# A change to a kernel

A Trainium2 kernel in raw Bass. Each change is traced through the code before it is run; then its result is given, and at the end why.

## The inputs

From the reference program:

~~~python
D_MODEL = 1024
BATCH = 1
SEQ = 256
DEPTH = 1
D_CONV = 512
CONV_GROUPS = 8
CONV_WIDTH = 3
HG_HEADS = 4
HG_KD = 128
HG_VD = 128
D_HG = HG_HEADS * HG_KD
D_MIX = D_CONV + D_HG
D_IN = 3 * D_CONV + 4 * D_HG
CHUNK = 32
PEER_HEADS = 8
N_KEYS = 128
N_EXPERTS = N_KEYS * N_KEYS
D_QUERY = 256
HALF_Q = D_QUERY // 2
PEER_TOPK = 16
TOKEN_BLOCK = 128
EPS = 1e-6
N_META = 16
GRID_W = 64
NA_WIN_ROWS = 8
NA_WIN_COLS = 16
NA_HEADS = 8
NA_HEAD_DIM = 64
NA_WIDTH = NA_HEADS * NA_HEAD_DIM
GLA_HEADS = 4
GLA_DK = 64
GLA_DV = 128
GLA_KW = GLA_HEADS * GLA_DK
GLA_VW = GLA_HEADS * GLA_DV
GLA_GATE_RANK = 16
GLA_GATE_TAU = 16.0
GLA_CHUNK = 64
MIX_WIDTH = NA_WIDTH + GLA_VW
IN_COLS = 3 * NA_WIDTH + 2 * GLA_KW + 2 * GLA_VW + 2 * GLA_GATE_RANK
D_FF = 2816
CONV_W = 3
RMS_EPS = 1e-6
_drawn_inputs = setup_inputs
def setup_inputs(seed=0):
    out = dict(first_inputs(seed))
    for name, value in second_inputs(seed + 1).items():
        if name != "x":
            out[name + "_2"] = value
    return out
def setup_inputs(seed=0):
    import zlib
    import numpy as np
    out = dict(_drawn_inputs(seed))
    spreads = {}
    factors = {'hg_lb_logits': 3.21, 'ffn_conv_b_2': 3.546}
    for name, (base, spread) in spreads.items():
        noise = np.random.default_rng([zlib.crc32(name.encode()), seed]).standard_normal(out[name].shape)
        drawn = base * np.exp(spread * noise) if base else spread * noise
        out[name] = __import__('jax').numpy.asarray(drawn.astype(out[name].dtype))
    for name, factor in factors.items():
        out[name] = (out[name] * factor).astype(out[name].dtype)
    return out
~~~

## The kernel

This version passes the check below. Parts that the changes do not touch are left out, as marked.

~~~python
import itertools
from contextlib import ExitStack
import numpy as np
import concourse.bass as bass
from concourse import mybir
ALU = mybir.AluOpType
ACT = mybir.ActivationFunctionType
AX = mybir.AxisListType
F32 = mybir.dt.float32
F32R = mybir.dt.float32r
U32 = mybir.dt.uint32
P = 128
# ... lines 13 to 74 left out
def build(nc, xT, metaT, vec, keysT, rpb, w_in, w_out, wq, u_tab, v_tab, w_in2, up_f, up_b, w_o2,
          w_ff1, w_ff2, out):
    ctx = ExitStack()
    with ctx:
# ... lines 79 to 96 left out
        arena = deck.enter_context(nc.sbuf_tensor("arena", [P, LOW], F32))
# ... lines 98 to 102 left out
        deck.close()
        UH, UL = (sb(n, [P, 8, LF], F32R) for n in ("uh", "ul"))
        YH, YL = (sb(n, [P, 22, T], F32R) for n in ("yh", "yl"))
        WH2, WL2 = (sb(n, [P, 4, 1024], F32R) for n in ("wh", "wl"))
        left = sb("left", [P, 3872])
        ps = [ctx.enter_context(nc.psum_tensor(f"ps{i}", [P, 512], F32)) for i in range(8)]
        bank = Psum(ps)
        def V(name, i, n=1):
            return vecs[:, VEC[name] + i:VEC[name] + i + n]
        def cutter(at, end):
            place = [at]
            def take(n):
                a = place[0]
                place[0] += n
                assert place[0] <= end, place[0]
                return arena[:, a:a + n]
            return take
        KEY = arena[:, 0:2048].rearrange("p (g n) -> p g n", g=16)
        MIX = eight(arena[:, 2176:4224])
        SQF = arena[:, 4224:6272]
        SQ = eight(SQF)
        XT = eight(arena[:, 6528:8576])
        RS = arena[:, 8576:9600]
        U = arena[:, 9600:10632].rearrange("p (k t) -> p k t", k=4)
        DEC = arena[:, 10632:10664]
        lbt = arena[:, 10664:10688]
        mx, e0, e1, lb, omlb, t4 = (lbt[:, 4 * i:4 * i + 4] for i in range(6))
        XG = eight(arena[:, 10880:12928])
        RS1, RSQ = arena[:, 6272:6528], MIX[:, 7, :]
        RC1, RC2 = arena[:, 10688:10690], arena[:, 10690:10692]
        take = cutter(12928, LOW)
        CC, CB, Q, KH, GG, VN, SG, E1, E2, E3, KN, AT = (take(1024) for _ in range(12))
        QD, KD, KE, OT = four(Q), four(E2), four(E3), four(KH)
        VN3, KN3 = (x.rearrange("p (i n) -> p i n", i=2) for x in (VN, KN))
        AT3 = AT.rearrange("p (i h c) -> p i h c", i=2, h=4)
        ST = [SQF[:, 512 * i:512 * i + 512] for i in range(2)]
        g3 = GG.rearrange("p (n c) -> p n c", c=32)
        bi = bias.rearrange("p (g t) -> p g t", g=16)
        take = cutter(2176, LOW)
        QT = take(4096).rearrange("p (g t) -> p g t", g=16)
        H0 = arena[:, 4352:6528].rearrange("p (k t) -> p k t", k=8)
        take = cutter(6528, LOW)
        take(2048)
        X1A, H2A = take(1024), take(1024)
        take = cutter(10880, LOW)
        take(2048)
        X1B, H2B = take(1024), take(1024)
        X1N, H2N = (X1A, X1B), (H2A, H2B)
        SC = [take(2048) for _ in HALVES]
        TV16 = take(512)
        TVs = [TV16[:, 32 * h:32 * h + 32] for h in range(16)]
        RSU = TV16[:, 0:L]
        TIs = [take(32) for _ in range(4)]
        CVs = [take(16) for _ in range(16)]
        AI, BI, EX, EY = ([take(16) for _ in range(4)] for _ in range(4))
        GT, AA, WW = ([take(128) for _ in HALVES] for _ in range(3))
        SM = take(64)
        GM, GE, EPS2 = SM[:, 24:32], SM[:, 32:40], SM[:, 40:41]
        DG = [take(128) for _ in range(4)]
        gbuf = [take(1024) for _ in range(3)]
# ... lines 163 to 169 stand in the diff
        NG = len(gbuf)
        UT = eight(arena[:, 0:8 * L])
        MX = eight(arena[:, 2176:4352])
        parts = [(arena, 6528, LOW), (high, 8192, 12288)]
        def take2(n):
            t, a, end = parts[0]
            if a + n > end:
                parts.pop(0)
                t, a, end = parts[0]
            assert a + n <= end
            parts[0] = (t, a + n, end)
            return t[:, a:a + n]
        NQ, NKT, NV, GQK = (four(take2(4 * L)) for _ in range(4))
        WR = eight(arena[:, 6528:6528 + 8 * L])
        GV, GS = (four(take2(4 * L)) for _ in range(2))
        ZT = take2(L)[0:32, :]
        LA, PR, EB = (take2(4 * L) for _ in range(3))
        TOT, DC = (take2(20).rearrange("p (j n) -> p j n", n=5) for _ in range(2))
        VNA, VGL, KEN = (take2(3 * 512).rearrange("p (i n) -> p i n", i=3) for _ in range(3))
        AM = take2(128)
        AG2 = (take2(512), take2(512))
        SSB = [take2(128) for _ in range(16)]
        RS2 = take2(L)
        PM = take2(128)
        PT = [take2(384)]
        PP = take2(8 * L)
        PT += [take2(384) for _ in HALVES]
        PT0 = take2(128)
        SQN, RN = four(KEN.rearrange("p i n -> p (i n)")[:, 0:4 * L]), RS2
        MS = take2(96)
        AGF = NV.rearrange("p k t -> p (k t)")
        AG = (AGF[:, 0:512], AGF[:, 512:1024])
        EA, RG = PP[:, 0:4 * L], PP[:, 4 * L:8 * L]
        SQG = LA
        la4, pr4, eb4, ea4, sqg4, rg4 = (four(x) for x in (LA, PR, EB, EA, SQG, RG))
        OG = GV
        SQ3 = eight(PP)
        P3s = [PM[0:16, 0:128].rearrange("p (h t) -> p h t", h=8)]
        P3s += [bi.rearrange("p (h i) t -> p i h t", i=2)[:, i, :, :] for i in HALVES]
        H1, U3 = eight(bias[:, 0:8 * LF]), eight(bias[:, 8 * LF:16 * LF])
        WRF, SQ3F, UTF, H0F = (x[:, :, F0:L] for x in (WR, SQ3, UT, H0))
        CV2 = [left[:, T * i:T * i + T] for i in range(4)]
        YT = [left[:, 1024 + T * i:1024 + T * i + T] for i in HALVES]
        SQ5 = eight(left[:, 1536:1536 + 8 * LF])
        RS4 = left[:, 3600:3600 + LF]
        H1N = left[:, 1536:3584].rearrange("p (i d) -> p i d", i=2)
        GROW = bias[:, 8 * LF:8 * LF + 1024]
        DGN = [bias[:, 8 * LF + 1024 + 128 * k:8 * LF + 1152 + 128 * k] for k in range(8)]
        ZG = [[bias[:, 8 * LF + 1024 + 512 * i:8 * LF + 1536 + 512 * i] for i in HALVES],
              [left[:, 512 + 512 * i:1024 + 512 * i] for i in HALVES]]
        JUNK = left[:, 0:512]
        SS, BS, RZ = left[:, 3860:3864], left[:, 3864:3866], left[:, 3866:3868]
        def cols(w, n0, n1):
            return [(0, w.rearrange("(k p) n -> p k n", p=P)[:, 0:NK, n0:n1])]
        chunks = [cols(w_in, 512 * j, 512 * j + 512) for j in (3, 4, 5, 6, 0, 1, 2)]
        chunks[0] = [(128, cols(w_in, 1664, 2048)[0][1])]
        chunks += [cols(w_out, 512 * j, 512 * j + 512) for j in range(2)]
        chunks += [cols(wq, 512 * j, 512 * j + 512) for j in range(4)]
        chunks += [cols(w_in2, 512 * j, 512 * j + 512) for j in range(4)]
        chunks.append(cols(w_in2, 3072, 3104))
# ... lines 230 to 317 left out
        wq_t = steps("wq_pe", WQ)
        wq_a = steps("wq_act", WQ)
# ... lines 320 to 331 left out
        PICKS, LAG = 256, 20
        ON_DVE = range(236, 256, 2)
        ON_PE = [m for m in range(PICKS) if m not in ON_DVE]
        PE_AT = {m: n for n, m in enumerate(ON_PE)}
        GATHERS = []
        for k in range(PICKS + LAG):
            GATHERS += ([("u", k)] if k < PICKS else []) + ([("v", k - LAG)] if k >= LAG else [])
        BUFFER, FORMER, LANDS, users = [], [], [], [[] for _ in gbuf]
        for g in range(len(GATHERS)):
            if g < WIDER:
                b = g % EARLY
            elif g < WIDEST:
                b = (EARLY + g - WIDER) % LATER
            else:
                b = (LATER + g - WIDEST) % NG
# ... lines 347 to 351 left out
        dot = steps("dot", list(range(PICKS)))
# ... lines 353 to 453 left out
            for j in R4:
                bank.add(("u", j), u_v[j])
                yield
            for j in R4:
                bank.add(("cb", j), cb_v[j, 4])
                if j >= 2:
                    bank.add(("cn", j - 2), cn_a[j - 2, "ln"])
                yield
        def plan_recurrence():
            for x in ("kn", "at"):
                for i in HALVES:
                    bank.add((x, i), r_a[x, i])
                    yield
            for i in HALVES:
                bank.add(("o", i), r_a["ot", i], hold=True)
            for n in range(7):
                bank.add(("s", n), r_v[n, 0 if n == 0 else 3])
                yield
            for i in HALVES:
                bank.release(("o", i))
            yield
            for i in HALVES:
                bank.add(("hsum", i), r_a["ln", i])
            yield
        def weave(conv, rec):
            for n in range(12):
                if n == 2:
                    next(rec, None)
                next(conv, None)
                for _ in range(2 if n < 2 else 1):
                    next(rec, None)
            for _ in rec:
                pass
            for _ in conv:
                pass
        weave(plan_conv(), plan_recurrence())
        bank.add(("cn", 2), cn_a[2, "ln"])
        for k in R8:
            bank.add(("x1", 0, k), x1_v[k])
            if k == 1:
                bank.add(("cn", 3), cn_a[3, "ln"])
        def turns(c):
            return TURNS[0:2] if c == 0 else TURNS[2:6] if c == 2 else TURNS[6:8]
        for part in HALVES:
            for j in (2 * part, 2 * part + 1):
                bank.add(("wq", 0, j, 0), wq_a[0, j, 0])
            bank.add(("sc", 0, 0, part), sc_a[0, 0, part])
            if part == 0:
                bank.add(("n2", 0), n2_rs[0, "ln"])
        for x in turns(0):
            bank.add(("turn", x), turn_a[x])
        for j in R4:
            bank.add(("wq", 1, j, 0), wq_a[1, j, 0])
        bank.add(("sc", 0, 1), sc_a[0, 1])
        for k in R8:
            bank.add(("x1", 1, k), xt_a[k])
        def query_turns(k, half_tile, root, tile, score, turned):
            if 10 <= k < 14:
                half_tile(0, k - 10)
            elif k == 14:
# ... lines 514 to 521 stand in the diff
            elif k == 33:
                score(1, 0)
# ... lines 524 to 533 stand in the diff
        def plan_root():
            bank.add(("n2", 1), n2_rs[1, "ln"])
        def plan_tile(c, j):
            bank.add(("wq", c, j), wq_a[c, j])
        def plan_score(i, c):
            bank.add(("sc", i, c), sc_a[i, c])
        def plan_turned(c):
            for x in turns(c):
                bank.add(("turn", x), turn_a[x])
        def plan_join(i):
            yield
            yield
# ... lines 546 to 555 stand in the diff
                    for c in (1, 0):
                        bank.add(("jr", i, c), jn_v[i]["t", 4 * c + 3])
                    yield
        def picks(turn, join):
            first = join(0)
            for k in range(PICKS + LAG):
                turn(k)
                if k > 128 + LAG and k % 4 == 3:
                    next(first, None)
            for _ in first:
                pass
            for _ in join(1):
                pass
        def plan_turn(k):
            query_turns(k, plan_half, plan_root, plan_tile, plan_score, plan_turned)
            m = k - LAG
            if m in (0, 128):
                for half in HALVES:
                    bank.add(("pay", m // 128, half), jn_v[m // 128]["p%d" % half], hold=True)
            if m in (128, 255):
                for half in HALVES:
                    bank.release(("pay", m // 255, half))
        picks(plan_turn, plan_join)
        def plan_linear():
            bank.add("z", lin_v["z"])
            yield
            def gates():
                for j in R4:
                    bank.add(("dk", j), dk_v["b", j])
                yield
                yield
                yield
                yield
            gate = gates()
            for x in ("gv", "gs"):
                for j in R4:
                    bank.add((x, j), lin_v[x, j])
                    next(gate, None)
                    yield
            for x in ("gl", "ke"):
                for i in range(3):
                    bank.add((x, i), nt_a[x][i])
                    yield
            for i, d in ID:
                for hh in HALVES:
                    bank.add(("am", i, d, hh), am_a[i, d, hh])
                yield
            for x in SDP:
                bank.add(("st",) + x, st_v[x + (1,)])
                yield
            for pair in HALVES:
                for h in (2 * pair, 2 * pair + 1):
                    bank.add(("og", h), og_a[h], hold=True)
                yield
                yield
                for h in (2 * pair, 2 * pair + 1):
                    bank.release(("og", h))
            yield
            for h in R4:
                bank.add(("osum", h), og_a[h, "ln"])
# ... lines 616 to 679 left out
        for n, (c, _, _, last) in enumerate(jobs2):
            if last:
                freed[c] = f_lo[n]
        def gathered(kind, k):
            g = GATHER_AT[kind, k]
            return gbuf[BUFFER[g]], (l_g[BUFFER[g]], LANDS[g])
# ... lines 686 to 695 left out
        def split_high(e, n, jobs, wh, wl, made, used):
# ... lines 697 to 701 left out
            elif n == 1 or jobs[n - 1][0] != jobs[n][0]:
# ... lines 703 to 753 left out
        def _(e):
# ... lines 755 to 781 left out
            e.wait_ge(*gathered("v", PICKS - 1)[1])
# ... lines 783 to 797 left out
        def _(e):
# ... lines 799 to 913 left out
            def scores(i, c, part=None):
                where = (i, c) if part is None else (i, c, part)
                b = fresh(e, ("sc",) + where)
                for n, g in enumerate(R4 if part is None else (2 * part, 2 * part + 1)):
                    if c < 2:
                        e.wait_ge(*wq_a[c, g, i])
                    elif i == 0:
# ... lines 921 to 923 left out
                m.then_inc(*sc_t.by(where))
            def turned(c):
                if c == 2:
                    e.wait_ge(*xt_a[7])
                for x in turns(c):
                    src, i, h = (XG if x[0] == "h2" else XT), x[1], x[2]
                    b = fresh(e, ("turn", x))
                    for k in R4:
                        m = flip128(e, b[:, 128 * k:128 * k + 128], src[:, 4 * h + k, 128 * i:128 * i + 128])
                    m.then_inc(*turn_t.by(x))
            def half_tile(c, j, i=1):
                b = fresh(e, ("wq", c, j, i))
                if j == 0 and i == 0:
                    e.wait_ge(*landed[9 + c])
                for k in R8:
                    if c == j == 0:
                        e.wait_ge(*xg_a[i, k])
                    m = e.matmul(b[:, 0:128], slot(9 + c)[:, k, 128 * j:128 * j + 128], XG[:, k, 128 * i:128 * i + 128],
                                 start=(k == 0), stop=(k == 7))
                m.then_inc(*wq_t.by((c, j, i)))
            def token_sums(i):
                b = fresh(e, ("n2", i))
                e.wait_ge(*n2_sq[i, 7])
                for k in R8:
                    m = e.matmul(b[:, 0:1], SQ[:, k, 128 * i:128 * i + 128], one[:, 0:1], start=(k == 0), stop=(k == 7))
                m.then_inc(*n2_t.by(i))
            for part in HALVES:
                for j in (2 * part, 2 * part + 1):
                    half_tile(0, j, 0)
                if part == 0:
                    e.wait_ge(*KEY_IN)
                scores(0, 0, part)
                if part == 0:
                    token_sums(0)
            turned(0)
            for j in R4:
                half_tile(1, j, 0)
            scores(0, 1)
            for j in R8:
                x1_tile(1, j, MORDER)
            def query_root():
                token_sums(1)
            def query_tile(c, j):
                e.wait_ge(*landed[9 + c])
                b, rows = fresh(e, ("wq", c, j)), rows_of(9 + c)
                for k in R8:
                    w = rows[k // 4][:, k % 4, :] if len(rows) == 2 else rows[0][:, k, :]
                    m = e.matmul(b[:, 0:T], w[:, 128 * j:128 * j + 128], XG[:, k, :], start=(k == 0), stop=(k == 7))
                m.then_inc(*wq_t.by((c, j)))
            def join(i):
                x, v, a, t = X1N[i], jn_v[i], jn_a[i], jn_t[i]
                c0, c1 = SPAN[i]
                def turned_rows(name, step, c, ready):
                    b = fresh(e, (name, i, c))
                    e.wait_ge(*ready)
                    for k in R4:
                        m = flip128(e, b[:, 128 * k:128 * k + 128], x[:, 512 * c + 128 * k:512 * c + 128 * k + 128])
                    m.then_inc(*t.by((step, c)))
                yield
                yield
# ... lines 984 to 989 stand in the diff
                        e.wait_ge(*landed[13 + q])
                    for k in JROWS:
                        if n == 0:
                            e.wait_ge(*(v if k < 4 else a)["u", k])
                        m = e.matmul(b[:, 0:c1 - c0], slot(13 + q)[:, k, 128 * j:128 * j + 128], UT[:, k, c0:c1],
                                     start=(k == JROWS[0]), stop=(k == JROWS[-1]))
# ... lines 996 to 1001 stand in the diff
                        e.matmul(b[:, 0:c1 - c0], one[:, :], sq[:, 0, :], start=True, stop=True).then_inc(*njs[i].sum.by(0))
                        yield
                    if n == 5:
                        for c in (1, 0):
                            turned_rows("jr", "r", c, v["xn"])
                        yield
            def turn(k):
                query_turns(k, half_tile, query_root, query_tile, scores, turned)
                m = k - LAG
                if m < 0 or m in ON_DVE:
                    return
                i, col = m // 128, m % 128
                src, here = gathered("v", m)
                pay = [fresh(e, ("pay", i, h)) if col == 0 else bank["pay", i, h] for h in HALVES]
                e.wait_ge(*dg_a[m])
                e.wait_ge(*here)
                for half in (HALVES if m < PICKS - 1 else (0,)):
                    mm = e.matmul(pay[half][:, :], DG[PE_AT[m] % 4], src[:, 512 * half:512 * half + 512],
                                  start=(col == 0), stop=(m in (127, ON_PE[-2] if half else ON_PE[-1])))
                mm.then_inc(*pay_t.by(m))
            picks(turn, join)
            def natural(x, src, dst):
                for i, (t0, n) in enumerate(KEYS if x == "na" else TT):
                    b = fresh(e, (x, i))
                    for j in R4:
                        m = flip128(e, b[0:n, 128 * j:128 * j + 128], src[:, j, t0:t0 + n])
                    m.then_inc(*nt_t[x].by(i))
                    yield
            def linear():
                e.wait_ge(*landed[17])
                fp32_tile(e, fresh(e, "z"), slot(17), 0, 32, UT, L, lin_t.by("z"))
                yield
                def gates():
                    e.wait_ge(*lin_v["z"])
                    e.wait_ge(*UP_IN)
                    for j in R4:
                        b = fresh(e, ("dk", j))
                        e.matmul(b[:, 0:L], upz[:, 128 * j:128 * j + 128], ZT, start=True, stop=True).then_inc(*dk_t.by(j))
                    yield
                    yield
                    yield
                    yield
                gate = gates()
                for c, x in enumerate(("gv", "gs")):
                    e.wait_ge(*landed[18 + c])
                    for j in R4:
                        fp32_tile(e, fresh(e, (x, j)), slot(18 + c), j, P, UT, L, lin_t.by((x, j)))
                        next(gate, None)
                        yield
                e.wait_ge(*lin_v["gv", 3])
                yield from natural("gl", GV, VGL)
                e.wait_ge(*dk_v["e_", 1])
                yield from natural("ke", eb4, KEN)
                for i, d in ID:
                    t0, n = TT[i]
                    for hh in HALVES:
                        b = fresh(e, ("am", i, d, hh))
                        r = slice(64 * hh, 64 * hh + 64)
                        for h in (hh, hh + 2):
                            j, o = 2 * d + h // 2, n * (h // 2)
# ... lines 1062 to 1233 left out
        def _(e):
# ... lines 1235 to 1355 left out
                e.activation(E1, E1, ACT.Exp, scale=-0.5).then_inc(*r_a.by("exp"))
                yield
            weave(conv(), recurrence())
            def gained(i, k):
                tk = slice(128 * i, 128 * i + 128)
                if i:
                    e.wait_ge(*x1_t[1, k])
                    src = bank["x1", 1, k][:, 0:128]
                else:
                    e.wait_ge(*x1_v[k])
                    src = XT[:, k, tk]
                copy(XG[:, k, tk], src, xg_a.by((i, k)), V("norm_ffn", k))
                e.activation(SQ[:, k, tk], src, ACT.Square).then_inc(*n2_sq.by((i, k)))
                if i:
                    copy(XT[:, k, tk], src, xt_a.by(k))
            def token_root(i):
                r = RC2[:, i:i + 1]
                e.wait_ge(*n2_t[i])
                e.activation(r, bank["n2", i][:, 0:1], ACT.Ln, bias=eps[:, 0:1], scale=1.0 / D).then_inc(*n2_rs.by((i, "ln")))
                e.wait_ge(*n2_rs[i, "ln"])
                e.activation(r, r, ACT.Exp, scale=-0.5).then_inc(*n2_rs.by((i, "exp")))
            for k in R8:
                gained(0, k)
            def score(i, c):
                e.wait_ge(*sc_t[i, c])
                copy(SC[i][:, 512 * c:512 * c + 512], bank["sc", i, c][:, :], sc_a.by((i, c)))
            def turned(c):
                for x in turns(c):
                    dst, i, h = (H2N if x[0] == "h2" else X1N)[x[1]], x[1], x[2]
                    if x == ("h2", 1, 0):
                        e.wait_ge(*n2_rs[1, "exp"])
                    e.wait_ge(*turn_t[x])
                    copy(dst[:, 512 * h:512 * h + 512], bank["turn", x][:, :], turn_a.by(x),
                         RC2[:, i:i + 1] if x[0] == "h2" else 1.0)
            for part in HALVES:
                for j in (2 * part, 2 * part + 1):
                    e.wait_ge(*wq_t[0, j, 0])
                    copy(QT0[:, j, :], bank["wq", 0, j, 0][:, 0:128], wq_a.by((0, j, 0)))
                e.wait_ge(*sc_t[0, 0, part])
                copy(SC[0][:, 256 * part:256 * part + 256], bank["sc", 0, 0, part][:, 0:256], sc_a.by((0, 0, part)))
                if part == 0:
                    token_root(0)
            e.wait_ge(*n2_rs[0, "exp"])
            turned(0)
            def half_tile(c, j, i=1):
                e.wait_ge(*wq_t[c, j, i])
                copy(QT[:, 4 * c + j, 128:256] if i else QT0[:, 4 * c + j, :], bank["wq", c, j, i][:, 0:128],
                     wq_a.by((c, j, i)))
            for j in R4:
                half_tile(1, j, 0)
            score(0, 1)
            for k in R8:
                gained(1, k)
            def query_root():
                token_root(1)
            def query_tile(c, j):
                e.wait_ge(*wq_t[c, j])
                copy(QT[:, 4 * c + j, :], bank["wq", c, j][:, 0:T], wq_a.by((c, j)))
            def join(i):
                x, v, a, t = X1N[i], jn_v[i], jn_a[i], jn_t[i]
# ... lines 1416 to 1429 stand in the diff
                        e.activation(sq[:, k, 0:16], H0[:, k, 0:16], ACT.Square).then_inc(*a.by(("ms", k)))
                for k in JROWS:
                    if k == 0:
# ... lines 1433 to 1442 stand in the diff
                    e.activation(RSU[:, 0:16], b[:, 0:16], ACT.Ln, bias=eps[:, 0:1], scale=1.0 / D).then_inc(*rs.by("meta ln"))
                    e.wait_ge(*rs["meta ln"])
                e.wait_ge(*jn_v[0]["tiny"])
                e.activation(RSU[:, c0 + 16 * (1 - i):c1], b[:, 16 * (1 - i):], ACT.Ln, bias=EPS2,
                             scale=1.0 / D).then_inc(*rs.by("ln"))
                e.wait_ge(*rs["ln"])
                e.activation(RSU[:, c0:c1], RSU[:, c0:c1], ACT.Exp, scale=-0.5).then_inc(*rs.by("exp"))
                e.wait_ge(*v["p0"])
                e.activation(SC[i][:, 0:1024], x, ACT.Square, accum_out=ss).then_inc(*a.by("sq"))
                e.wait_ge(*a["sq"])
                e.activation(ss, ss, ACT.Ln, bias=eps[:, 0:1], scale=1.0 / D).then_inc(*a.by("ln"))
                e.wait_ge(*a["ln"])
                e.activation(ss, ss, ACT.Exp, scale=-0.5).then_inc(*a.by("exp"))
# ... lines 1456 to 1462 stand in the diff
                    e.activation(aa, aa, ACT.Gelu).then_inc(*gel.by(h))
                    exp_and_log()
                if k % 16 == 9 and k < PICKS:
                    h = k // 16
                    gt = GT[h // 8][:, 16 * (h % 8):16 * (h % 8) + 16]
                    e.wait_ge(*sel[h, "g0"])
                    e.activation(gt, gt, ACT.Exp).then_inc(*sel_a.by(h))
                m = k - LAG
                if m < 0:
                    query_turns(k, half_tile, query_root, query_tile, score, turned)
                if m < 0 or m in ON_DVE:
                    return
                n = PE_AT[m]
                e.wait_ge(*wgt[m // 16])
# ... lines 1477 to 1484 stand in the diff
            def natural(x, dst):
                for i, (t0, n) in enumerate(KEYS if x == "na" else TT):
                    e.wait_ge(*nt_t[x][i])
                    copy(dst[0:n, i, :], bank[x, i][0:n, :], nt_a[x].by(i))
                    yield
            def linear():
                yield
                def gates():
                    yield
                    e.wait_ge(*dk_v["abs"])
                    e.activation(EB, EB, ACT.Exp, scale=-1.0).then_inc(*dk_a.by("exp"))
                    e.wait_ge(*dk_a["exp"])
                    e.activation(EB, EB, ACT.Ln, bias=1.0).then_inc(*dk_a.by("ln"))
                    e.wait_ge(*dk_v["t1"])
                    e.activation(DC, TOT, ACT.Exp).then_inc(*dk_a.by("dc"))
                    yield
                    yield
                    e.wait_ge(*dk_v["a3"])
                    e.activation(EA, PR, ACT.Exp).then_inc(*dk_a.by("ea"))
                    e.activation(PR, PR, ACT.Exp, scale=-1.0).then_inc(*dk_a.by("ei"))
                    e.activation(EB, EB, ACT.Exp).then_inc(*dk_a.by("eb"))
                    yield
                gate = gates()
                for _ in range(8):
                    next(gate, None)
                    yield
                e.wait_ge(*lin_v["gs", 3])
                yield from natural("gl", VGL)
                yield from natural("ke", KEN)
                for i, d in ID:
                    n = TT[i][1]
                    dst = AM[0:16, 64 * d:64 * d + 64] if i == 0 else (AG, AG2)[i - 1][d]
                    if (i, d) == (1, 0):
                        e.wait_ge(*nt_t["na"][2])
                    for hh in HALVES:
                        e.wait_ge(*am_t[i, d, hh])
                        copy(dst.rearrange("p (a b c) -> p b a c", a=2, b=2)[:, hh, :, :],
                             bank["am", i, d, hh][0:n, 0:2 * n].rearrange("p (a c) -> p a c", a=2), am_a.by((i, d, hh)))
                    yield
                e.wait_ge(*dk_v["e_", 1])
                e.wait_ge(*lin_v["gs", 3])
                e.activation(sqg4, GS, ACT.Exp, scale=-1.0).then_inc(*gs_a.by("e"))
                def silu():
                    for h in R4:
                        x = sqg4[:, h, :]
                        if h == 0:
                            e.wait_ge(*gs_a["e"])
                        e.activation(x, x, ACT.Ln, bias=1.0).then_inc(*gs_a.by((h, "ln")))
                        e.wait_ge(*gs_a[h, "ln"])
                        e.activation(x, x, ACT.Exp, scale=-1.0).then_inc(*gs_a.by((h, "exp")))
                        yield
                gate = silu()
                for n, _ in enumerate(SDP):
                    yield
                    if n % 4 == 3:
                        next(gate)
                e.wait_ge(*nt_t["gl"][2])
                for pair in HALVES:
                    yield
                    for h in (2 * pair, 2 * pair + 1):
# ... lines 1545 to 1688 left out
        def _(e):
# ... lines 1690 to 1876 left out
                                    ALU.is_equal).then_inc(*sel.by((h, ("eq", q))))
                    e.wait_ge(*sel[h, ("eq", q)])
                    e.tensor_tensor(eq, eq, repeat(TI[:, q, :], 16), ALU.mult).then_inc(*sel.by((h, ("mul", q))))
                    e.wait_ge(*sel[h, ("mul", q)])
                    e.tensor_reduce(res, eq, AX.X, ALU.add).then_inc(*sel.by((h, ("red", q))))
                    yield
                e.wait_ge(*sel[h, ("red", 1)])
                e.scalar_tensor_tensor(out=ex, in0=ex, scalar=128.0, in1=ey, op0=ALU.mult,
                                       op1=ALU.add).then_inc(*sel.by((h, "id")))
                e.wait_ge(*sel[h, "id"])
                e.tensor_copy(ids[:, 16 * h:16 * h + 16], ex).then_inc(*sel.by((h, "ids")))
                yield
                if c == 0:
                    e.wait_ge(*n2_rs[i, "exp"])
                e.tensor_scalar(GT[i][:, 16 * c:16 * c + 16], CV, CV[:, 0:1], RC2[:, i:i + 1], ALU.subtract,
                                ALU.mult).then_inc(*sel.by((h, "g0")))
                yield
            def gate(h):
                gt, sm = GT[h // 8][:, 16 * (h % 8):16 * (h % 8) + 16], SM[:, h:h + 1]
                e.wait_ge(*sel_a[h])
                e.tensor_reduce(sm, gt, AX.X, ALU.add).then_inc(*gate_v.by((h, "sum")))
                e.wait_ge(*gate_v[h, "sum"])
                e.reciprocal(sm, sm).then_inc(*gate_v.by((h, "inv")))
                e.wait_ge(*gate_v[h, "inv"])
                e.tensor_scalar(gt, gt, sm, None, ALU.mult).then_inc(*gate_v.by((h, "out")))
            for _ in select(0):
                pass
            def join(i):
                x, v, a, t = X1N[i], jn_v[i], jn_a[i], jn_t[i]
                c0, c1 = SPAN[i]
                ss = SM[:, 16 + i:17 + i]
                def pay(half):
                    xs = x[:, 512 * half:512 * half + 512]
                    e.tensor_tensor(xs, bank["pay", i, half][:, :], xs, ALU.add).then_inc(*v.by(f"p{half}"))
                if i:
                    e.wait_ge(*acc_v[ON_DVE[-1]])
                    e.wait_ge(*pay_t[ON_PE[-2]])
                    pay(1)
                    e.wait_ge(*v["p1"])
                    src, here = gathered("v", PICKS - 1)
                    e.wait_ge(*here)
                    e.wait_ge(*wgt[15])
                    e.scalar_tensor_tensor(out=x[:, 512:1024], in0=src[:, 512:1024], scalar=WW[1][:, 127:128],
                                           in1=x[:, 512:1024], op0=ALU.mult, op1=ALU.add).then_inc(*v.by("v"))
                    e.wait_ge(*pay_t[ON_PE[-1]])
                    pay(0)
                else:
                    e.wait_ge(*turn_a["x1", 0, 1])
                    e.wait_ge(*pay_t[127])
                    pay(1)
                    pay(0)
                yield
                if i == 0:
                    e.tensor_tensor(GM, V("norm_f", 0, 8), V("mix_pre", 0, 8), ALU.mult).then_inc(*v.by("gain"))
                    e.tensor_tensor(GE, V("norm_f", 0, 8), V("norm_f", 0, 8), ALU.mult).then_inc(*v.by("square"))
                    e.wait_ge(*v["square"])
                    e.tensor_scalar(GE, GE, EPS, None, ALU.add).then_inc(*v.by("plus"))
                    e.memset(EPS2, EPS * EPS).then_inc(*v.by("tiny"))
                    e.wait_ge(*META_IN)
                    for k in R8:
# ... lines 1937 to 1948 stand in the diff
                    x2 = sq[:, 4 * c:4 * c + 4, 16 * (1 - i):]
                    e.wait_ge(*a["s", 4 * c + 3])
                    e.tensor_tensor(x2, x2, widen(GE[:, 4 * c:4 * c + 4], 128), ALU.mult).then_inc(*v.by(("s", c)))
                if i == 0:
                    e.wait_ge(*a["ms", 7])
# ... lines 1954 to 1960 stand in the diff
                    if n == 0:
                        e.wait_ge(*njs[i].rs["exp"])
                    e.wait_ge(*t["j", q, j])
                    e.scalar_tensor_tensor(out=dst[:, j, c0:c1], in0=bank["jp", i, ("j", q, j)][:, 0:c1 - c0],
                                           scalar=0.125 if q == 0 or (q == 3 and j < 2) else 1.0, in1=RSU[:, c0:c1],
                                           op0=ALU.mult, op1=ALU.mult).then_inc(*v.by(("j", q, j)))
                    if n == 3:
                        e.wait_ge(*a["exp"])
                        e.tensor_scalar(x, x, ss, None, ALU.mult).then_inc(*v.by("xn"))
                    if n == 7:
                        for k in JROWS:
                            if k % 4 == 0:
                                e.wait_ge(*t["r", k // 4])
                            e.tensor_scalar(H0[:, k, 16 + 128 * i:144 + 128 * i],
                                            bank["jr", i, k // 4][:, 128 * (k % 4):128 * (k % 4) + 128], V("norm_f", k), None,
                                            ALU.mult).then_inc(*v.by(("t", k)))
                    if n:
                        yield
            selecting = itertools.chain.from_iterable(select(h) for h in HEADS[1:])
            for _ in range(12):
                next(selecting)
            def turn(k):
                if k in (0, 128):
                    e.wait_ge(*turn_a["h2", k // 128, 1])
                if k < PICKS:
                    src, here = gathered("u", k)
                    e.wait_ge(*here)
                    e.tensor_tensor_reduce(src, src, H2N[k // 128], 1.0, 0.0, ALU.mult, ALU.add,
                                           AA[k // 128][:, k % 128:k % 128 + 1]).then_inc(*dot.by(k))
                if k % 16 == 13 and k < PICKS:
                    gate(k // 16)
                if k % 16 == 1 and 16 < k < PICKS + 16:
                    h = k // 16 - 1
                    i, cols_ = h // 8, slice(16 * (h % 8), 16 * (h % 8) + 16)
                    e.wait_ge(*gel[h])
                    e.wait_ge(*gate_v[h, "out"])
                    e.tensor_tensor(WW[i][:, cols_], AA[i][:, cols_], GT[i][:, cols_], ALU.mult).then_inc(*wgt.by(h))
                if k >= 14:
                    next(selecting, None)
                m = k - LAG
                if m not in ON_DVE:
                    return
                n = ON_DVE.index(m)
                src, here = gathered("v", m)
                w = WW[1][:, m - 128:m - 127]
                e.wait_ge(*here)
                e.wait_ge(*wgt[m // 16])
                e.wait_ge(*(acc_v[m - 2] if n else turn_a["x1", 1, 1]))
                e.scalar_tensor_tensor(out=X1N[1], in0=src, scalar=w, in1=X1N[1], op0=ALU.mult,
                                       op1=ALU.add).then_inc(*acc_v.by(m))
            picks(turn, join)
            e.wait_ge(*jn_v[1]["j", 3, 3])
            def linear():
                e.wait_ge(*lin_t["z"])
                e.tensor_tensor(ZT, bank["z"][0:32, 0:L], RSU[0:32, :], ALU.mult).then_inc(*lin_v.by("z"))
                yield
                def gates():
                    for j in R4:
                        e.wait_ge(*dk_t[j])
                        e.tensor_scalar(la4[:, j, :], bank["dk", j][:, 0:L], V("bias_g", j), None,
# ... lines 2021 to 2070 left out
                for n, (s, d, pair) in enumerate(SDP):
# ... lines 2072 to 2077 left out
                    elif s == 0:
# ... lines 2079 to 2255 left out
        def _(e):
# ... lines 2257 to 2287 left out
            for g, (kind, k) in enumerate(GATHERS):
                if kind == "u" and k % 16 == 0:
                    e.wait_ge(*sel[k // 16, "ids"])
                if g == WIDER:
                    e.wait_ge(*sc_t[1, 1])
                if g == WIDEST:
# ... lines 2294 to 2296 left out
                e.indirect_dma_start(out=gbuf[BUFFER[g]], out_offset=None, in_=u_tab if kind == "u" else v_tab,
                                     in_offset=bass.IndirectOffsetOnAxis(ap=ids[:, k:k + 1], axis=0)
                                     ).then_inc(l_g[BUFFER[g]], 16)
            e.wait_ge(*row_used(users[EARLY - 1][-1]))
# ... lines 2301 to 2377 left out
~~~

## The check

Each version is built for the chip and then run in the instruction-level simulator with its race detector on. The run must end, and the outputs must be finite and agree with the reference within bounds. A version can fail by a data race, a semaphore race, a deadlock, NaN or inf, wrong values, a read of memory that it has not written, or a refusal by the build. The simulator fills memory that was never written with NaN and refuses most reads of bytes that still belong to an earlier tile.

## Change 1, to the kernel above

~~~diff
--- before.py
+++ after.py
@@ -163,7 +163,7 @@
         QT0 = X1A.rearrange("p (g t) -> p g t", g=8)
         gbuf += [high[:, 8192 + 1024 * i:9216 + 1024 * i] for i in range(4)]
         gbuf.append(mask2[:, 0:1024])
-        EARLY, WIDER, WIDEST = len(gbuf), 64, 96
+        EARLY, WIDER, WIDEST = len(gbuf), 64, 106
         gbuf += [arena[:, 2176 + 1024 * i:3200 + 1024 * i] for i in HALVES]
         LATER = len(gbuf)
         gbuf += [bias[:, 1024 * i:1024 * i + 1024] for i in range(4)]
@@ -514,8 +514,11 @@
                 root()
             elif 16 <= k < 20:
                 half_tile(1, k - 16)
-            elif k in (20, 23, 26, 29):
-                tile(2, (k - 20) // 3)
+            elif k == 20:
+                tile(2, 0)
+                tile(2, 1)
+            elif k in (24, 28):
+                tile(2, (k - 16) // 4)
             elif k == 32:
                 score(0, 2)
                 score(1, 2)
@@ -524,10 +527,11 @@
                 score(1, 1)
             elif k in (35, 36):
                 turned(2 if k == 35 else 1)
-            elif k in (40, 44, 48, 52):
-                tile(3, (k - 40) // 4)
-            elif k == 56:
+            elif k in (42, 47, 52, 57):
+                tile(3, (k - 42) // 5)
+            elif k == 62:
                 score(0, 3)
+            elif k == 66:
                 score(1, 3)
         def plan_half(c, j):
             bank.add(("wq", c, j, 1), wq_a[c, j, 1])
@@ -546,10 +550,12 @@
             for c in (1, 0):
                 bank.add(("jt", i, c), jn_a[i]["s", 4 * c + 3])
                 yield
+            yield
             for n, x in enumerate(JP):
                 bank.add(("jp", i, x), jn_v[i][x])
                 yield
                 if n == 1:
+                    yield
                     bank.add(("nj", i), njs[i].rs["ln"])
                     yield
                 if n == 5:
@@ -984,6 +990,7 @@
                 for c in (1, 0):
                     turned_rows("jt", "t", c, v["p0"] if c == 0 else v["v" if i else "p1"])
                     yield
+                yield
                 for n, (_, q, j) in enumerate(JP):
                     b = fresh(e, ("jp", i, ("j", q, j)))
                     if i == j == 0:
@@ -996,6 +1003,7 @@
                     m.then_inc(*t.by(("j", q, j)))
                     yield
                     if n == 1:
+                        yield
                         b = fresh(e, ("nj", i))
                         sq = SC[i][:, 0:8 * (c1 - c0)].rearrange("p (k t) -> p k t", k=8)
                         e.wait_ge(*v["half", 2])
@@ -1416,14 +1424,15 @@
                 c0, c1 = SPAN[i]
                 ss = SM[:, 16 + i:17 + i]
                 sq = SC[i][:, 0:8 * (c1 - c0)].rearrange("p (k t) -> p k t", k=8)
-                yield
-                yield
+                for _ in range(3):
+                    yield
                 e.wait_ge(*jn_v[0]["gain"])
                 e.wait_ge(*t["t", 1])
                 for k in JROWS[:4]:
                     copy(UT[:, k, 16 + 128 * i:144 + 128 * i], bank["jt", i, 1][:, 128 * (k - 4):128 * (k - 4) + 128],
                          a.by(("u", k)), GM[:, k:k + 1])
-                yield
+                for _ in range(3):
+                    yield
                 if i == 0:
                     e.wait_ge(*META_IN)
                     for k in R8:
@@ -1433,10 +1442,8 @@
                         e.wait_ge(*v["u", 3])
                     e.activation(sq[:, k, 16 * (1 - i):], bank["jt", i, k // 4][:, 128 * (k % 4):128 * (k % 4) + 128],
                                  ACT.Square).then_inc(*a.by(("s", k)))
-                yield
-                yield
-                yield
-                yield
+                for _ in range(3):
+                    yield
                 b, rs = bank["nj", i][:, 0:c1 - c0], njs[i].rs
                 e.wait_ge(*njs[i].sum[0])
                 if i == 0:
@@ -1456,7 +1463,7 @@
                 for _ in JP[2:]:
                     yield
             def turn(k):
-                if k % 16 == 0 and 0 < k <= PICKS:
+                if k % 16 == 3 and 3 < k <= PICKS + 3:
                     h = k // 16 - 1
                     aa = AA[h // 8][:, 16 * (h % 8):16 * (h % 8) + 16]
                     e.wait_ge(*dot[16 * h + 15])
@@ -1477,8 +1484,9 @@
                 if n >= 4:
                     e.wait_ge(*pay_t[ON_PE[n - 4]])
                 copy(DG[n % 4], ident[:, :], dg_a.by(m), WW[m // 128][:, m % 128:m % 128 + 1])
-                query_turns(k, half_tile, query_root, query_tile, score, turned)
-                if k == 60:
+                if k >= LAG + 4:
+                    query_turns(k - 4, half_tile, query_root, query_tile, score, turned)
+                if k == 72:
                     e.dma_start(H0[:, :, 0:16], metaT.rearrange("(k p) t -> p k t", p=P)).then_inc(l_meta, 16)
             picks(turn, join)
             e.wait_ge(*jn_t[1]["j", 3, 3])
@@ -1937,12 +1945,14 @@
                         e.tensor_scalar(UT[:, k, 0:16], H0[:, k, 0:16], V("mix_pre", k), None,
                                         ALU.mult).then_inc(*v.by(("m", k)))
                     e.wait_ge(*v["gain"])
-                yield
-                yield
+                for _ in range(3):
+                    yield
                 e.wait_ge(*t["t", 0])
                 for k in R4:
                     e.tensor_scalar(UT[:, k, 16 + 128 * i:144 + 128 * i], bank["jt", i, 0][:, 128 * k:128 * k + 128],
                                     GM[:, k:k + 1], None, ALU.mult).then_inc(*v.by(("u", k)))
+                for _ in range(3):
+                    yield
                 e.wait_ge(*jn_v[0]["plus"])
                 sq = SC[i][:, 0:8 * (c1 - c0)].rearrange("p (k t) -> p k t", k=8)
                 for c in (1, 0):
@@ -1954,7 +1964,7 @@
                 for n, w in enumerate((4, 2, 1)):
                     e.wait_ge(*(v["half", n - 1] if n else v["s", 0]))
                     e.tensor_tensor(sq[:, 0:w, :], sq[:, 0:w, :], sq[:, w:2 * w, :], ALU.add).then_inc(*v.by(("half", n)))
-                for _ in range(5):
+                for _ in range(3):
                     yield
                 for n, (_, q, j) in enumerate(JP):
                     dst = (NQ, NKT, NV, GQK)[q]
~~~

### Trace

1. The hunks in order.
- `WIDEST` goes from 96 to 106. It decides when the four `bias` buffers join `gbuf`, and moves `BUFFER`, `FORMER`, `LANDS` and `users`.
- `query_turns`: tiles (2,0) and (2,1) both run at k=20, (2,2) at 24, (2,3) at 28. Tiles (3,j) run at 42, 47, 52, 57, `score(0,3)` at 62 and `score(1,3)` at 66.
- `plan_join` and the PE `join`: one yield before `JP`, and one before `nj`.
- ACT `join`: yields become 3, 3, 3.
- ACT `turn`: Gelu moves to k%16==3, `query_turns` runs as k-4 from k=24, and the metadata DMA moves to k=72.
- DVE `join`: yields become 3, then 3 new, then 3.

2. Does ACT skip or repeat a query turn? For `m < 0`, k=0..19 calls `query_turns(k)`. From `k >= LAG + 4` = 24 it calls 20, 21, and so on. ACT turns 20..23 call nothing. The last query, 66, runs at ACT turn 70. Each index runs once, in order. The return for `m in ON_DVE` begins at turn 256, well after 70.

3. Tile arithmetic. k=24 gives (24-16)//4=2 and k=28 gives 3. (42,47,52,57) give 0..3. `elif` precedence: 24 and 28 match no earlier branch, and 33, 35 and 36 remain. All four tiles of c=2 precede score 32, and all of c=3 precede 62.

4. Could the four-turn delay make a cycle between PE and ACT? ACT turn t first waits `pay_t[ON_PE[n - 4]]`, which PE produces in turn t-4. Query q runs at ACT turn q+4, after that wait, so it needs PE's pay of turn q. PE runs `query_turns(k,...)` before its own pay. PE turn p may therefore wait only for ACT queries q ≤ p-1; waiting on query p itself would be a cycle.
- Operand waits: score(0,2) at p=32 needs `wq_a[2,3]`, q=28. score(0,3) at 62 needs `wq_a[3,3]`, q=57. Both satisfy the limit.
- score(1,3) at 66 follows score(0,3) on the same PE queue, after the same copies.

5. Do the banks satisfy that limit? From turn 20 two of eight banks are held for `pay`, leaving six. The text of `Psum` is left out; with oldest-first reuse the six go to w20, w21, w22, w23, sc02, sc12. At p=33, sc10 and sc11 take the w20 and w21 banks (q=20). At p=35 the four turns take w22 (q=24), w23 (q=28), sc02 and sc12 (q=32). At p=36 the two turns take sc10 and sc11 (q=33). All are at most p-1. At p=20 the two tiles and two pay banks follow the half tiles and the root of ACT turns 11..14, which are not delayed. No single query turn takes more than four banks. The doubled tile at k=20 fits.

6. Plan order against PE order. Both give two yields, two `jt` steps, a bare yield, jp0, jp1, a bare yield, nj, jp2..jp5, jr1, jr0. Both are driven by `picks`. The `bank.add` sequence therefore equals the `fresh` sequence, including its interleaving with `pay`.

7. Join steps, where step s runs at k=147+4s. PE: jt at 3 and 4, jp0 at 6, jp1 at 7, nj at 9, jp2 at 10, jp5 at 13, jr at 14 and 15. ACT: `u` copies at 4, squares at 7, root at 10. DVE: pay at 1, `gain` at 2, `u` at 5, products and halves at 8, jp0 and jp1 at 11, jp3 with `xn` at 13, jp5 at 15.
- ACT 4 waits `t["t", 1]`, PE 3. DVE 5 waits `t["t", 0]`, PE 4. PE 6 waits those.
- ACT 7 waits `v["u", 3]`, DVE 5. DVE 8 waits ACT 7. PE 9 waits `v["half", 2]`, DVE 8. ACT 10 waits PE 9.
- DVE 11 waits ACT 10. PE 14 waits `v["xn"]`, DVE 13.
Each wait points at an earlier step.

8. Is every join(0) action finished before join(1)? k=151..275 gives 32 calls, PE needs about 25, and `for _ in first: pass` drains any rest. In join(1) only yields moved, so the order of instructions per engine is the same.

9. Gelu. `3 < k <= 259` with k%16==3 gives k=19..259, h=0..15: complete. DVE turn 17 waits `gel[0]`, ACT turn 19. ACT turns 17 and 18 need PE half tiles only. DVE turn 33 waits `gel[1]` at the head of ACT turn 35, after turn 34, which needs pay of PE turn 30 and `wgt[0]` from DVE turn 17. `dot[31]` is earlier than DVE turn 33. At the end, DVE 257 waits ACT 259. ACT 257 needs PE turn 252 and `wgt[14]` (DVE 241), ACT 258 returns, and `dot[255]` is DVE turn 255. There is no cycle. The consumer `wgt[15]` starts with m=240, turn 260.

10. Does a join step stand between DVE turn 16a+1 and ACT turn 16a+3? Steps run after turns with k%4==3, and Gelu is at the head of its turn. The last ACT join step before it is at 16a-1, whose suppliers are at or before that turn. It closes.

11. Late scores against selection. `sc_a[0,3]` now lands at ACT turn 66, `sc_a[1,3]` at 70. Heads are consumed in order by `next(selecting)` once per turn; the first yields of `select` are left out. Even a DVE wait near turn 61 would need ACT 66, which needs `wgt[2]` (DVE 49), PE turn 62 and gather v42, none from a later DVE turn. Delay only.

12. `WIDEST`. g=20+2(k-20) for u, so 106 is u63 and v42 is g=105. In the middle phase b=(8+g-64)%10: g=105 gives 9. Then g=106 gives 10, 109 gives 13, and 110 gives 0, whose former gather was 96. The rotation stays aligned, and `LANDS` is indexed by the same list. Each buffer keeps its own `l_g`, as the Trainium skill's DMA page asks for one semaphore per in-flight slot.

13. What does gpsimd wait for at g==106? Those lines are left out. If it is the last c=3 tile, PE turn 57 needs pays through v36, g=93, already issued. score(0,3) at turn 62 needs pays through v41, g=103, also issued. A wait on score(1,3) would need v45, g=111, and would lock; but `bias` shares no bytes with `QT`, which lies in `arena`, so nothing printed calls for that. The tile shift of five turns equals the gather shift of ten. The verdict cannot rest on that unseen line.

14. Last gather: g=511 is in buffer (10+405)%14=9, arena 3200:4224, where it used to be buffer 5. `UT` ends at 2176 and `H0` starts at 4352, so join(1) misses it. DVE and PE address it through `gathered("v", PICKS - 1)`. `NQ` to `GQK` start at 6528. Some later prefetch waits are left out.

15. Metadata DMA at k=72 writes `H0[:, :, 0:16]`, over `QT` groups of c=2 and 3. Their last reader is score(1,3), and ACT waits `sc_t[1, 3]` at turn 70 before issuing at 72. The skill's TensorE page states that matmuls complete in program order, which covers score(0,3). Left at k=60 it would have raced; it was moved. Readers wait `META_IN`.

16. Squares into `SC[0]` at k=175 and `RSU` at k=187 come later than before, so no early overwrite appears. Operand shapes are unchanged, so nothing new is likely to be illegal.

17. Weighing: no certain fault. The riskiest new access is the metadata write over `QT`, closed by ACT's `e.wait_ge(*sc_t[i, c])` at turn 70. The leftover risk is a deadlock at the unseen `WIDEST` wait. The forecast is a pass.

Verdict before the run: it passes the check (chance of passing: 85 in 100).

### Result

The version passed the check.

## Why change 1 passed

A near version failed with a data race:

~~~text
RaceCondition: Single-core race (core 0)
WRITE(arena) without proper synchronization with prior op WRITE(arena) which is Activation instruction #233, but this WRITE is only synchronized with Activation instructions through #232. The current op is SDMA packets on HWDGE queue of Activation (qActDynamicHW) engines 0,1,2,3,4,5,6,7,8,9,10,11,12,13,14,15 (#3 on engine 0).
Prior Instruction I-5508 : ACT Activation wait:S[wq_pe]>=23 out=[dt.float32@arena_set+5760:[[25300, 128], [1, 256]]] in=[dt.float32@ps7_set:[[512, 128], [1, 256]], 0, 1, 0] func=ActivationFunctionType.Copy  update:S[wq_act]++1
[cut]
~~~

From that version to this one:

~~~diff
--- before.py
+++ after.py
@@ -1487,5 +1487,5 @@
                 if k >= LAG + 4:
                     query_turns(k - 4, half_tile, query_root, query_tile, score, turned)
-                if k == 60:
+                if k == 72:
                     e.dma_start(H0[:, :, 0:16], metaT.rearrange("(k p) t -> p k t", p=P)).then_inc(l_meta, 16)
             picks(turn, join)
~~~

The easiest place to break was the metadata load. `H0[:, :, 0:16]` starts at arena column 4352 with a stride of 272, so its eight pieces fall in `QT` groups 8 to 15, which are the tiles with c=2 and c=3. The change makes these later on ACT: tile (3,2) is query 52, run at turn 56 through `query_turns(k - 4, ...)`. Tile (3,3) runs at 61, and the scores at 66 and 70.

With `k == 60` the DMA came before ACT's `e.wait_ge(*sc_t[i, c])` for c=3. The near run names Activation #233, writing arena+5760 after `S[wq_pe]>=23`. Column 5760 is 2176 + 14·256, group 14, tile (3,2); piece k=6 of the load, 5984:6000, lies inside it. The DMA was synchronized only through #232.

At `k == 72` both score waits stand ahead of it on ACT. PE's scores follow the tile copies, though the `i == 0` wait is left out. The older kernel reached its c=3 scores at turn 56, before 60.

The deciding rule, from the message: the DMA's write must be synchronized with the engine's earlier write, and being issued later on ACT's queue did not do that. That the load would also have overtaken the tile (3,3) copy and the score reads comes from the code and is not run separately.

On a chip. No chip run of this version is shown, and a pass in the simulator leaves that open.

The trace in hindsight. The forecast was right. Step 15 decided it: it found the overlap with the c=2 and c=3 groups, placed the last `sc_t` wait at turn 70 and said that `k=60` "would have raced", which the near run confirms. Recounted, one detail is false: step 7 puts PE's `jr` at steps 14 and 15. In `plan_join` and in the PE `join` the `yield` stands after the `for c in (1, 0)` loop, so both `jr` turns run at step 14. Both wait for `v["xn"]`, DVE step 13, so the conclusion stands.

Step 5 assumed the text of `Psum`, step 11 the opening of `select`, and step 13 the unseen `WIDEST` wait. The pass settles the step 13 doubt only so far as this version builds and runs without a deadlock; it does not show which semaphore is waited on. Step 15's chain also leans on the left-out PE wait for c=3. The trace named no second fault.

To carry over. When a change delays an engine's share of a schedule, recompute the turn of every DMA it issues into reused memory. Check that a completion wait covering the last writer and reader of those bytes still comes before the DMA.
